# A change to a kernel

A Trainium2 kernel in raw Bass. Each change is traced through the code before it is run; then its result is given, and at the end why.

## The inputs

From the reference program:

~~~python
D_MODEL = 1024
BATCH = 1
SEQ = 512
DEPTH = 1
HG_HEADS = 4
HG_DIM = 128
HG_WIDTH = HG_HEADS * HG_DIM
HG_CHUNK = 64
AT_HEADS = 8
AT_KV_GROUPS = 2
AT_HEAD_DIM = 64
AT_WIDTH = AT_HEADS * AT_HEAD_DIM
AT_KV_WIDTH = AT_KV_GROUPS * AT_HEAD_DIM
Q_LORA = 256
IDX_HEADS = 8
IDX_DIM = 64
TOPK_MAX = 256
Q_BLOCK = 128
REL_BUCKETS = 32
REL_MAX_DIST = 128
D_FF = 4 * D_MODEL
EPS = 1e-6
IN_WIDTHS = (HG_WIDTH, HG_WIDTH, HG_WIDTH, HG_WIDTH,
             Q_LORA, AT_KV_WIDTH, AT_KV_WIDTH,
             IDX_DIM, IDX_HEADS,
             D_MODEL, D_MODEL)
IN_COLS = sum(IN_WIDTHS)
kernel_name = "hybrid_hgrn2_dsa_gated_block"
_drawn_inputs = setup_inputs
def setup_inputs(seed: int = 0) -> dict:
    key = jax.random.key(seed)
    ks = jax.random.split(key, 20)
    f32 = jnp.float32
    def w(k, shape, fan_in):
        return jax.random.normal(k, shape, f32) * (fan_in ** -0.5)
    def gain(k, shape):
        return 1.0 + 0.02 * jax.random.normal(k, shape, f32)
    return {
        "x": jax.random.normal(ks[0], (BATCH, SEQ, D_MODEL), f32),
        "attn_norm_g": gain(ks[1], (DEPTH, D_MODEL)),
        "w_in": w(ks[2], (DEPTH, D_MODEL, IN_COLS), D_MODEL),
        "hgrn_lb_logits": jax.random.normal(ks[3], (DEPTH + 1, HG_WIDTH), f32),
        "hgrn_norm_g": gain(ks[4], (DEPTH, HG_WIDTH)),
        "w_up_hgrn": w(ks[5], (DEPTH, HG_WIDTH, D_MODEL), HG_WIDTH),
        "q_norm_g": gain(ks[6], (DEPTH, Q_LORA)),
        "w_uq": w(ks[7], (DEPTH, Q_LORA, AT_WIDTH), Q_LORA),
        "w_iq": w(ks[8], (DEPTH, Q_LORA, IDX_HEADS * IDX_DIM), Q_LORA),
        "idx_k_norm_g": gain(ks[9], (DEPTH, IDX_DIM)),
        "idx_k_norm_b": 0.02 * jax.random.normal(ks[10], (DEPTH, IDX_DIM), f32),
        "rel_bias": 0.5 * jax.random.normal(ks[11], (REL_BUCKETS, AT_HEADS), f32),
        "w_up_attn": w(ks[12], (DEPTH, AT_WIDTH, D_MODEL), AT_WIDTH),
        "w_o": w(ks[13], (DEPTH, D_MODEL, D_MODEL), D_MODEL),
        "mlp_norm_g": gain(ks[14], (DEPTH, D_MODEL)),
        "w_mlp_in": w(ks[15], (DEPTH, D_MODEL, D_FF), D_MODEL),
        "w_mlp_out": w(ks[16], (DEPTH, D_FF, D_MODEL), D_FF),
        "final_norm_g": gain(ks[17], (D_MODEL,)),
    }
def setup_inputs(seed=0):
    import zlib
    import numpy as np
    out = dict(_drawn_inputs(seed))
    spreads = {}
    factors = {'hgrn_norm_g': 8.0,
     'q_norm_g': 6.429,
     'idx_k_norm_g': 6.682,
     'idx_k_norm_b': 7.197,
     'mlp_norm_g': 3.286,
     'final_norm_g': 2.863}
    for name, (base, spread) in spreads.items():
        noise = np.random.default_rng([zlib.crc32(name.encode()), seed]).standard_normal(out[name].shape)
        drawn = base * np.exp(spread * noise) if base else spread * noise
        out[name] = __import__('jax').numpy.asarray(drawn.astype(out[name].dtype))
    for name, factor in factors.items():
        out[name] = (out[name] * factor).astype(out[name].dtype)
    return out
~~~

## The kernel

This version passes the check below. Parts that the changes do not touch are left out, as marked.

~~~python
from contextlib import ExitStack
import numpy as np
import concourse.bass as bass
from concourse import mybir
F32 = mybir.dt.float32
F32R = mybir.dt.float32r
I32 = mybir.dt.int32
ALU = mybir.AluOpType
ACT = mybir.ActivationFunctionType
AX = mybir.AxisListType
P = 128
T = 512
D = 1024
NT = T // P
KD_ = D // P
HG = 4
HGW = HG * P
C = P
LEVELS = 7
AH, DH = 8, 64
GR = 2
QL = 256
IH = 8
TOPK = 128
BUCKETS = 32
F = 4 * D
EPS = 1e-6
NEG = -1.0e30
FILL = -3.0e38
TAKEN = -3.4e38
SLAB = 1024
SLOTS = 4
AHEAD = 3
PLAN = ([("hf", j) for j in range(4)] + [("hq", j) for j in range(4)] + [("c0", j) for j in range(4)]
# ... lines 35 to 37 left out
NPLAN = len(PLAN)
FB = 512
NFB = F // FB
PER_FB = 8
NSLAB = NPLAN + NFB * PER_FB
AT_SLAB = {k: n for n, k in reversed(list(enumerate(PLAN)))}
K_IDENT, K_MASK, K_RESET, K_CAUSAL = 0, P, P + LEVELS * 64, P + LEVELS * 64 + T
K_FLIP = K_CAUSAL + P
K_COLS = K_FLIP + P
V_ATTN, V_MLP, V_Q, V_HG, V_LB0, V_LB1, V_IKG, V_IKB = 0, 8, 16, 18, 22, 26, 30, 31
V_COLS = 32
PRODUCTS = (1, 7, 4, 5, 6, 3, 2)
WIN = 2 * P
TI = T - P
BT_LEN = P + WIN
def build(nc, x, slabs, vecs, consts, onehot, rel_bias, final_g, out):
    with ExitStack() as ctx:
        at = [0]
        base = 16512
        def place(name, off_kb, cols, dt=F32, rows=P):
            return nc.alloc_sbuf_tensor_at(name, [rows, cols], dt, offset=base + int(off_kb * 1024))
        def sem(name):
            return ctx.enter_context(nc.semaphore(name))
# ... lines 61 to 116 left out
        rt = [place(f"rt{i}", 185 + 2 * i, T) for i in range(2)]
        hv = place("hv", 136, 4 * T)
        br = {"11": place("br11", 88, SLAB), "12": place("br12", 92, SLAB),
              "21": place("br21", 96, SLAB), "22": place("br22", 100, SLAB)}
        acc = {p: place(f"acc{p}", 104 + 4 * i, SLAB) for i, p in enumerate((1, 4, 5, 6, 3))}
        wt1, wt2 = place("wt1", 145, SLAB), place("wt2", 149, SLAB)
        wt4 = place("wt4", 203.5, SLAB)
        sa, sb, sx = place("sa", 189, T), place("sb", 191, T), place("sx", 197.5, T)
# ... lines 125 to 148 left out
        bank = [ctx.enter_context(nc.psum_tensor(f"bank{b}", [P, 512], F32)) for b in range(8)]
        scratch = nc.dram_tensor("bias_rows", [AH, BT_LEN], F32).ap()
        raw_in = [sem(f"raw_in{s}") for s in range(SLOTS)]
        br_in = {k: sem(f"br_in{k}") for k in br}
        hi_done, lo_done, slab_used = sem("hi_done"), sem("lo_done"), sem("slab_used")
        full = [sem(f"full{b}") for b in range(8)]
        free = [sem(f"free{b}") for b in range(8)]
        const_in, fg_in, y_in, out_done = sem("const_in"), sem("fg_in"), sem("y_in"), sem("out_done")
        ident_in, vec_in = sem("ident_in"), sem("vec_in")
        x_in = [sem(f"x_in{t}") for t in range(NT)]
        names = ("sq_done rs_done xn_done hTh_done cqn_done kd_done stat_done mv_done ikn_done wix_done "
                 "cqh_done acc_done causal_done max_done rep_done am_done lbd_done lbs_done lb_done ghg_done "
                 "f_done k_done ln_done scan_done th_done diff_done ex_done xm_done a_zero d0_done d1_done "
                 "e1_done qd_done kk_done ro_done on_done oah_done scr_done bt_in bm_done e_done "
                 "rsum_done obh_done mix_done mxh_done mxl_done hv_done hh_done hl_done fin_done rq_done "
                 "rik_done ry_done rf_done pool_step acc_zero wt_done s_done ah_done al_done mix1_done mix2_done "
                 "mix3_done ymix_done mix4_done mix5_done iqh_done aqh_done kdh_done ikh_done ikl_done")
        S = {n: sem(n) for n in names.split()}
        SQ_X, SQ_CQ, SQ_HG, SQ_Y, SQ_F = 0, NT, 2 * NT, 2 * NT + 4 * HG, 3 * NT + 4 * HG
        side = {n: [] for n in range(NPLAN)}
        uses = [0] * 8
        def take(b):
            uses[b] += 1
            return b, uses[b] - 1
# ... lines 173 to 198 left out
        PRO = 1
        tiles = {n: v if v == "side" else [(b, u + PRO) for b, u in v] for n, v in tiles.items()}
        uses[4:8] = [PRO] * 4
        SIDEB = [4, 5, 6, 7]
        rot = [0]
        def nextb():
            b = SIDEB[rot[0] % 4]
            rot[0] += 1
            return take(b)
# ... lines 208 to 211 left out
        NU = len(units)
        idx_units = [(i, h) for i in (1, 2, 3) for h in range(IH)]
        rounds = TOPK // 8
        def spread(steps, first, last):
            span = last - first + 1
            for q, s in enumerate(steps):
                side[first + q * span // len(steps)].append(s)
        def file(n, *steps):
            side[n].extend(steps)
# ... lines 221 to 232 left out
        L_DIAG = 2
# ... lines 234 to 264 left out
        EARLY = (n_hi + 3, n_iq, n_uq, n_hg + 3)
        need = {"bias_rows": 1, "ikT": 1, "cqT": 2, "kdT": 3, "index": 1, "mul": 2, "diag": 4, "kT": 1, "out": 1, "state": 1,
                "oaT": 4, "flip": 1, "obT": 4}
        BK = {}
# ... lines 269 to 283 left out
        N_TOP = n_top
        mlp_bank = [(b, PRO + proj_use[b] if b < 4 else uses[b]) for b in range(8)]
        assert len({PRO + v for v in proj_use}) == 1
        MLP_K = [4, 0, 5, 6, 7, 1, 2, 3]
        MB = PRO + proj_use[0] + 1
        MB2 = [uses[4 + t] + 1 for t in range(NT)]
# ... lines 290 to 294 left out
        BY_COUNT = seen
        def used_up(n):
            if n in by_count:
                return slab_used, by_count[n]
            b, u = c1_bank if tiles[n] == "side" else tiles[n][-1]
            return full[b], u + 1
        NST = NFB - 1
        WPB = 4 + len(PRODUCTS)
        PBANKS = ((0, 1), (4, 5), (2, 3), (0, 1), (2, 3), (0, 1), (6, 7))
        KEPT = (1, 6)
        USE_B = [4, 4, 3, 3]
        def in_use(m, it):
            return it * USE_B[m] + MB
        def out_use(p, q, it):
            b = PBANKS[p][q]
            return it * USE_B[b] + (MB + {0: 1, 3: 2, 5: 3, 2: 1, 4: 2}[p])
        def product_full(p, q, it):
            b = PBANKS[p][q]
            return full[b], it + (MB2[b - 4] + 1) if p in KEPT else out_use(p, q, it) + 1
        def loop_blocks(eng, body, last):
            with eng.Fori(0, NST, 1) as it:
                body(it)
            last(NST)
        OUT_PARTS = [[slice(0, D)]] * (NT - 1) + [[slice(0, D // 2), slice(D // 2, D)]]
        def W_of(i):
            return (i + 1) * P
        SC_OFF = [0, 128, 384, 768]
        def sc_of(i):
            return sc[:, SC_OFF[i]:SC_OFF[i] + W_of(i)]
        def rows_hi(h):
            return slice(64 * (h % 2), 64 * (h % 2) + 64)
        def rows_lo(h):
            return slice(64 - 64 * (h % 2), 128 - 64 * (h % 2))
        def slab_view(t, s, kt):
            return t[s][:, :].rearrange("p (k c) -> p k c", k=kt)
# ... lines 330 to 339 left out
        hv3 = hv[:, :].rearrange("p (k t) -> p k t", k=4)
        def a_part(r, c):
            return hv3[:, 2 * c:2 * c + 2, 256 * r:256 * r + 256]
        def two(t):
            return t[:, :].rearrange("p (k t) -> p k t", k=2)
# ... lines 345 to 377 left out
        def _(sp):
# ... lines 379 to 382 left out
            def load(n):
                s = n % SLOTS
                if n >= SLOTS:
                    sp.wait_ge(lo_done, n - SLOTS + 1)
                sp.dma_start(raw[s][:, :], slabs[n]).then_inc(raw_in[s], 16)
            def mlp_slab(m, it):
                return slabs[bass.ds(it * PER_FB + (NPLAN + m), 1), :, :].rearrange("a p c -> (a p) c")
            def load_out(it):
                for k, m, after in (("11", 4, WPB - 3), ("12", 6, WPB - 5), ("22", 7, WPB - 1), ("21", 5, WPB)):
                    sp.wait_ge(lo_done, it * WPB + (NPLAN - WPB + after))
                    sp.dma_start(br[k][:, :], mlp_slab(m, it)).then_inc(br_in[k], 16)
# ... lines 394 to 418 left out
            for q, (t, c) in enumerate(parts_out):
                sp.wait_ge(S["fin_done"], q + 1)
                sp.dma_start(out_t[t][:, c], ys3[:, t, c]).then_inc(out_done, 16)
            sp.wait_ge(out_done, 16 * len(parts_out))
        @block.gpsimd
        def _(pool):
            pg = [0]
            def chain(ins):
                pg[0] += 1
                ins.then_inc(S["pool_step"], 1)
                pool.wait_ge(S["pool_step"], pg[0])
            def rsqrt_mean(dst, src, n, width):
                chain(pool.tensor_scalar(dst, src, 1.0 / width, EPS, ALU.mult, ALU.add))
                return pool.tensor_tensor(dst, dst, mhalf[:, 0:n], ALU.pow)
# ... lines 433 to 437 left out
            def do_side(s):
                if s[0] == "prep":
# ... lines 440 to 445 left out
                    mv3 = mv.rearrange("p (t c) -> p t c", c=2)
                    rsqrt_mean(rik, mv3[:, :, 1], NT, 1).then_inc(S["rik_done"], 1)
                if s[0] == "index":
                    _, u, i, h = s
# ... lines 450 to 458 left out
                if s[0] == "attn" and s[1] < NU:
# ... lines 460 to 475 left out
                    pool.tensor_tensor(bm[u % 2][:, far:w], bt3[:, h, WIN - (w - far):WIN], sc_of(i)[:, far:w],
                                       ALU.add).then_inc(S["bm_done"], 1)
            for n in range(NPLAN):
                for s in side[n]:
                    do_side(s)
            b, u = tiles[n_ub + 3][-1]
            pool.wait_ge(full[b], u + 1)
            for p in acc:
                pool.memset(acc[p][:, :], 0.0).then_inc(S["acc_zero"], 1)
            pool.wait_ge(S["sq_done"], SQ_Y + NT)
            chain(rsqrt_mean(rsy, ssy, NT, D))
            pool.tensor_tensor(r2y, rsy, rsy, ALU.mult).then_inc(S["ry_done"], 1)
            def block_(it):
                def arrived(k):
                    pool.wait_ge(br_in[k], it * 16 + 16)
                def stepped(signal, val):
                    pool.wait_ge(S[signal], it * 4 + val)
                arrived("11")
                arrived("12")
                pool.tensor_tensor(wt1[:, :], br["12"][:, :], br["11"][:, :], ALU.subtract).then_inc(S["wt_done"], 1)
                arrived("22")
                stepped("wt_done", 1)
                pool.tensor_tensor(br["12"][:, :], br["22"][:, :], br["12"][:, :], ALU.subtract).then_inc(S["wt_done"], 1)
                stepped("hv_done", 2)
                pool.tensor_tensor(two(sa), a_part(0, 0), a_part(1, 0), ALU.subtract).then_inc(S["s_done"], 1)
                stepped("wt_done", 2)
                pool.tensor_tensor(wt2[:, :], br["22"][:, :], wt1[:, :], ALU.subtract).then_inc(S["wt_done"], 1)
                arrived("21")
                stepped("wt_done", 3)
                pool.tensor_tensor(wt4[:, :], wt2[:, :], br["21"][:, :], ALU.subtract).then_inc(S["wt_done"], 1)
                stepped("hv_done", 4)
                pool.tensor_tensor(two(sb), a_part(1, 0), a_part(1, 1), ALU.add).then_inc(S["s_done"], 1)
                stepped("s_done", 2)
                pool.tensor_tensor(two(sx), two(sb), a_part(0, 0), ALU.subtract).then_inc(S["s_done"], 1)
                stepped("s_done", 3)
                pool.wait_ge(S["al_done"], it * 7 + 2)
                pool.tensor_tensor(two(sa), a_part(0, 1), two(sx), ALU.subtract).then_inc(S["s_done"], 1)
            def last_(it):
                for q in range(2):
                    pool.wait_ge(free[q], out_use(5, q, NST - 1) + 1)
                    pool.wait_ge(free[2 + q], out_use(4, q, NST - 1) + 1)
                pool.tensor_tensor(acc[6][:, :], acc[6][:, :], acc[1][:, :], ALU.add).then_inc(S["mix1_done"], 1)
                pool.tensor_tensor(acc[3][:, :], acc[3][:, :], acc[5][:, :], ALU.add).then_inc(S["mix2_done"], 1)
                pool.wait_ge(S["mix1_done"], 1)
                pool.wait_ge(S["mix2_done"], 1)
                pool.tensor_tensor(acc[3][:, :], acc[3][:, :], acc[6][:, :], ALU.add).then_inc(S["mix3_done"], 1)
                for q in range(2):
                    pool.wait_ge(free[4 + q], MB2[q] + 1)
                pool.tensor_tensor(acc[4][:, :], wt1[:, :], acc[4][:, :], ALU.subtract).then_inc(S["mix4_done"], 1)
                pool.tensor_tensor(acc[5][:, :], wt1[:, :], acc[5][:, :], ALU.add).then_inc(S["mix5_done"], 1)
            loop_blocks(pool, block_, last_)
            for t in range(NT):
                pool.wait_ge(S["sq_done"], SQ_F + NT + t + 1)
                c = slice(t, t + 1)
                chain(pool.tensor_tensor(ssf[:, c], ssf[:, c], ssg[:, c], ALU.add))
                rsqrt_mean(rsf[:, c], ssf[:, c], 1, D).then_inc(S["rf_done"], 1)
        @block.scalar
        def _(act):
            def hi(n):
                s = n % SLOTS
                act.wait_ge(raw_in[s], 16 * (n // SLOTS + 1))
                if n >= SLOTS:
                    act.wait_ge(*used_up(n - SLOTS))
                act.copy(whi[s][:, :], raw[s][:, :]).then_inc(hi_done, 1)
            def wait_full(bu):
                act.wait_ge(full[bu[0]], bu[1] + 1)
            squares = [0]
            def square(src, width, acc):
                if squares[0]:
                    act.wait_ge(S["sq_done"], squares[0])
                squares[0] += 1
                act.activation(junk[:, 0:width], src, ACT.Square, accum_out=acc).then_inc(S["sq_done"], 1)
            for t in range(NT):
                act.wait_ge(x_in[t], 16)
# ... lines 550 to 559 left out
            hi(2)
            def copy_out(dst, bu, signal, **kw):
                wait_full(bu)
                act.activation(dst, bank[bu[0]][:, :], kw.pop("func", ACT.Copy), **kw).then_inc(S[signal], 1)
            def evict(n):
                kind, j = PLAN[n]
# ... lines 566 to 582 left out
                if kind in ("iq", "uq"):
# ... lines 584 to 587 left out
                    for q, (b, u) in enumerate(tiles[n]):
                        wait_full((b, u))
                        for h in (2 * q, 2 * q + 1):
                            act.activation(dst[h][rows_hi(h), :], bank[b][rows_hi(h), 0:w], ACT.Copy,
                                           scale=scale).then_inc(S[signal], 1)
                if kind == "hq":
                    b, u = tiles[n][0]
# ... lines 595 to 604 left out
                if kind == "ga":
                    b, u = tiles[n][0]
                    wait_full((b, u))
                    if j == 0:
                        act.wait_ge(S["acc_done"], len(idx_units))
                        act.wait_ge(S["scr_done"], 16)
                    act.activation(tha3[:, j, :], bank[b][:, :], ACT.Tanh, scale=0.5).then_inc(free[b], 1)
# ... lines 612 to 715 left out
            def out_squares(c):
                b, u = BK["out", c][0]
                act.wait_ge(free[b], u + 1)
                for h in range(HG):
                    q = HG * c + h
                    square(hO3[:, c, h * P:(h + 1) * P], P, sso[:, q:q + 1])
# ... lines 722 to 738 left out
            def hi_in(m, it):
                s = (NPLAN + m) % SLOTS
                act.wait_ge(raw_in[s], it * 16 + 16 * ((NPLAN + m) // SLOTS + 1))
                act.copy(whi[s][:, :], raw[s][:, :]).then_inc(hi_done, 1)
            def hi_out(k, it):
                s = (NPLAN + 4 + k) % SLOTS
                act.copy(whi[s][:, :], w_src[k][:, :]).then_inc(hi_done, 1)
            def relu(m, it):
                act.wait_ge(full[m], in_use(m, it) + 1)
                if m >= 2:
                    act.wait_ge(S["hv_done"], it * 4 + (m - 1))
                act.activation(rt[m % 2][:, :], bank[m][:, :], ACT.Relu).then_inc(free[m], 1)
            def a_hi(k, it, signal, val):
                act.wait_ge(S[signal], it * 4 + val)
                act.activation(two(ah[k]), a_src[k], ACT.Copy).then_inc(S["ah_done"], 1)
            def block_(it):
                act.wait_ge(full[7], it + MB2[3])
                hi_in(3, it)
                relu(0, it)
                act.wait_ge(br_in["11"], it * 16 + 16)
                hi_out(0, it)
                relu(1, it)
                act.wait_ge(S["wt_done"], it * 4 + 2)
                hi_out(1, it)
                a_hi(0, it, "hv_done", 2)
                relu(2, it)
                act.wait_ge(S["wt_done"], it * 4 + 4)
                hi_out(2, it)
                a_hi(1, it, "s_done", 1)
                relu(3, it)
                hi_out(3, it)
                a_hi(2, it, "hv_done", 4)
                act.wait_ge(*product_full(0, 1, it))
                hi_out(4, it)
                a_hi(3, it, "s_done", 2)
                act.wait_ge(*product_full(1, 1, it))
                hi_out(5, it)
                a_hi(4, it, "s_done", 3)
                act.wait_ge(*product_full(2, 1, it))
                hi_out(6, it)
                a_hi(5, it, "s_done", 4)
                a_hi(6, it, "hv_done", 4)
                act.wait_ge(*product_full(4, 1, it))
                hi_in(0, it + 1)
                act.wait_ge(*product_full(5, 1, it))
                hi_in(1, it + 1)
                act.wait_ge(*product_full(6, 1, it))
                hi_in(2, it + 1)
            def last_(it):
                for m in range(4):
                    if m == 0:
                        hi_in(3, it)
                    else:
                        act.wait_ge(full[m - 1], in_use(m - 1, it) + 1)
                        k = m - 1
                        act.wait_ge(br_in[w_last_in[k]], it * 16 + 16)
                        s = (NPLAN + 4 + k) % SLOTS
                        act.copy(whi[s][:, :], w_last[k][:, :]).then_inc(hi_done, 1)
                    relu(m, it)
                    act.wait_ge(S["hv_done"], it * 4 + (m + 1))
                    act.activation(hh3[:, m, :], hv3[:, m, :], ACT.Copy).then_inc(S["hh_done"], 1)
                act.wait_ge(br_in[w_last_in[3]], it * 16 + 16)
                s = (NPLAN + 7) % SLOTS
                act.copy(whi[s][:, :], w_last[3][:, :]).then_inc(hi_done, 1)
            loop_blocks(act, block_, last_)
            for t in range(NT):
                act.wait_ge(free[4 + t], MB2[t] + 2)
                square(y3[:, t, 0:512], 512, ssf[:, t:t + 1])
            for t in range(NT):
                act.wait_ge(free[t], in_use(t, NST) + 2)
                square(y3[:, t, 512:D], 512, ssg[:, t:t + 1])
        @block.vector
        def _(dve):
            def lo(n):
                s = n % SLOTS
                dve.wait_ge(hi_done, n + 1)
                dve.tensor_tensor(wlo[s][:, :], raw[s][:, :], whi[s][:, :].bitcast(F32),
                                  ALU.subtract).then_inc(lo_done, 1)
            def wait_full(bu):
                dve.wait_ge(full[bu[0]], bu[1] + 1)
# ... lines 819 to 824 left out
            dve.tensor_tensor(lbd, vec[:, V_LB0:V_LB0 + 4], vec[:, V_LB1:V_LB1 + 4],
                              ALU.subtract).then_inc(S["lbd_done"], 1)
            dve.tensor_scalar(ghg, vec[:, V_HG:V_HG + 4], 0.5, None, ALU.mult).then_inc(S["ghg_done"], 1)
            def lo_scaled(dst, bu, scale, hi_ap, hi_sem, val):
                dve.wait_ge(S[hi_sem], val)
                dve.scalar_tensor_tensor(out=dst, in0=bank[bu[0]][:, :], scalar=scale, in1=hi_ap.bitcast(F32),
                                         op0=ALU.mult, op1=ALU.subtract).then_inc(free[bu[0]], 1)
            for k in range(KD_):
                lo_scaled(hTl3[:, k, :], (k, 0), vec[:, V_ATTN + k:V_ATTN + k + 1], hTh3[:, k, :], "hTh_done", k + 1)
            lo(1)
            dve.wait_ge(S["lbs_done"], 1)
            dve.tensor_scalar(oml, lb, -1.0, 1.0, ALU.mult, ALU.add).then_inc(S["lb_done"], 1)
            lo(2)
            def evict(n):
                kind, j = PLAN[n]
                if kind == "hf":
# ... lines 841 to 843 left out
                    dve.wait_ge(S["lb_done"], 1)
                    dve.tensor_scalar(f, f, oml[:, j:j + 1], lb[:, j:j + 1], ALU.mult, ALU.add).then_inc(S["f_done"], 1)
                    dve.wait_ge(S["f_done"], j + 1)
                    dve.tensor_scalar(k, f, -1.0, 1.0, ALU.mult, ALU.add).then_inc(S["k_done"], 1)
                if kind in ("iq", "uq"):
                    dst, w, scale, hi_sem = ((iqs_h, TI, 1.0, "iqh_done") if kind == "iq" else
                                             (aqs_h, T, DH ** -0.5, "aqh_done"))
                    if kind == "iq":
                        dve.wait_ge(S["ikh_done"], 1)
                        dve.tensor_tensor(ikl[:, :], ikd[:, :], ikh[:, :].bitcast(F32),
                                          ALU.subtract).then_inc(S["ikl_done"], 1)
                    for q, (b, u) in enumerate(tiles[n]):
                        dve.wait_ge(S[hi_sem], 2 * q + 2)
# ... lines 857 to 861 left out
                if kind == "hg" and j == 3:
                    for t, (b, u) in enumerate(tiles[n]):
                        dve.wait_ge(S["th_done"], t + 1)
                        dve.scalar_tensor_tensor(out=hSG3[:, t, :], in0=hSG3[:, t, :], scalar=1.0, in1=bank[b][:, :],
                                                 op0=ALU.add, op1=ALU.mult).then_inc(free[b], 1)
                if kind == "ua":
                    for q, (b, u) in enumerate(tiles[n]):
# ... lines 869 to 900 left out
            def do_side(s):
# ... lines 902 to 975 left out
                if k == "diff":
                    l = s[1]
                    B, H = 2 << l, 1 << l
# ... lines 979 to 986 left out
                if k == "mul":
                    l = s[1]
                    B, H = 2 << l, 1 << l
# ... lines 990 to 999 left out
                if k == "put":
                    l = s[1]
                    B, H = 2 << l, 1 << l
# ... lines 1003 to 1065 left out
                if k == "attn":
                    u = s[1]
                    bq, btp, bv = BK[s]
                    if u < NU:
# ... lines 1070 to 1075 left out
                        dve.tensor_tensor_reduce(tt[u % 3][:, 0:w], bank[bq[0]][:, 0:w], bm[u % 2][:, 0:w], -1.0,
                                                 3.4e38, ALU.add, ALU.min, nmx[:, u:u + 1]).then_inc(free[bq[0]], 1)
                    if bv is not None:
                        v = u - 3
# ... lines 1080 to 1088 left out
                if k == "obT":
                    for q in range(4):
                        b, u = BK[s][q]
                        dve.wait_ge(S["obh_done"], q + 1)
                        dve.tensor_tensor(obl3[:, q, :], bank[b][:, :], obh3[:, q, :].bitcast(F32),
                                          ALU.subtract).then_inc(free[b], 1)
            for n in range(NPLAN):
                first = [s for s in side[n] if s[0] in ("mul", "put")]
# ... lines 1097 to 1109 left out
            def final(t):
                dve.wait_ge(S["rf_done"], t + 1)
                for c in OUT_PARTS[t]:
                    dve.scalar_tensor_tensor(out=ys3[:, t, c], in0=y3[:, t, c], scalar=rsf[:, t:t + 1], in1=fg[:, c],
                                             op0=ALU.mult, op1=ALU.mult).then_inc(S["fin_done"], 1)
            def lo_op(q, src, it):
                s = (NPLAN + q) % SLOTS
                dve.wait_ge(hi_done, it * WPB + (NPLAN + q + 1))
                dve.tensor_tensor(wlo[s][:, :], src[:, :], whi[s][:, :].bitcast(F32), ALU.subtract).then_inc(lo_done, 1)
            def lo_in(m, it):
                lo_op(m, raw[(NPLAN + m) % SLOTS], it)
            def lo_out(k, it):
                lo_op(4 + k, w_src[k], it)
            def square_relu(m, it):
                dve.wait_ge(free[m], in_use(m, it) + 1)
                r_ = rt[m % 2][:, :]
                dve.tensor_tensor(hv3[:, m, :], r_, r_, ALU.mult).then_inc(S["hv_done"], 1)
            def a_lo(k, it):
                dve.wait_ge(S["ah_done"], it * 7 + (k + 1))
                dve.tensor_tensor(two(al[k]), a_src[k], two(ah[k]).bitcast(F32), ALU.subtract).then_inc(S["al_done"], 1)
            def gather(p, it):
                for q in range(2):
                    b = PBANKS[p][q]
                    dve.wait_ge(*product_full(p, q, it))
                    a_ = acc[PRODUCTS[p]][:, q * T:(q + 1) * T]
                    dve.tensor_tensor(a_, bank[b][:, :], a_, ALU.add).then_inc(free[b], 1)
            def block_(it):
                lo_in(3, it)
                square_relu(0, it)
                lo_out(0, it)
                square_relu(1, it)
                lo_out(1, it)
                a_lo(0, it)
                square_relu(2, it)
                lo_out(2, it)
                a_lo(1, it)
                square_relu(3, it)
                lo_out(3, it)
                a_lo(2, it)
                gather(0, it)
                a_lo(3, it)
                lo_out(4, it)
                a_lo(4, it)
                lo_out(5, it)
                gather(2, it)
                a_lo(5, it)
                a_lo(6, it)
                lo_out(6, it)
                gather(3, it)
                gather(4, it)
                lo_in(0, it + 1)
                gather(5, it)
                lo_in(1, it + 1)
                lo_in(2, it + 1)
            def add_y(t, half, src):
                yy = y3[:, t, half * 512:(half + 1) * 512]
                return dve.scalar_tensor_tensor(out=yy, in0=src, scalar=r2y[:, t:t + 1], in1=yy, op0=ALU.mult, op1=ALU.add)
            def last_(it):
                def w_lo(k):
                    lo_op(4 + k, w_last[k], it)
                def h_lo(m):
                    dve.wait_ge(S["hh_done"], m + 1)
                    dve.tensor_tensor(hl3[:, m, :], hv3[:, m, :], hh3[:, m, :].bitcast(F32),
                                      ALU.subtract).then_inc(S["hl_done"], 1)
                lo_in(3, it)
                dve.wait_ge(S["ry_done"], 1)
                for q in range(2):
                    dve.wait_ge(*product_full(6, q, NST - 1))
                    add_y(q, 0, bank[6 + q][:, :]).then_inc(free[6 + q], 1)
                    dve.wait_ge(free[6 + q], MB2[2 + q] + 1)
                    add_y(q, 0, acc[1][:, q * T:(q + 1) * T]).then_inc(S["ymix_done"], 1)
                dve.wait_ge(S["mix1_done"], 1)
                for q in range(2):
                    dve.wait_ge(*product_full(1, q, NST - 1))
                    dve.tensor_tensor(wt1[:, q * T:(q + 1) * T], bank[4 + q][:, :], acc[6][:, q * T:(q + 1) * T],
                                      ALU.add).then_inc(free[4 + q], 1)
                square_relu(0, it)
                h_lo(0)
                w_lo(0)
                square_relu(1, it)
                h_lo(1)
                w_lo(1)
                dve.wait_ge(S["mix3_done"], 1)
                for q in range(2):
                    add_y(q, 1, acc[3][:, q * T:(q + 1) * T]).then_inc(S["ymix_done"], 1)
                square_relu(2, it)
                h_lo(2)
                w_lo(2)
                for signal, half, p in (("mix4_done", 0, 4), ("mix5_done", 1, 5)):
                    dve.wait_ge(S[signal], 1)
                    for q in range(2):
                        add_y(2 + q, half, acc[p][:, q * T:(q + 1) * T]).then_inc(S["ymix_done"], 1)
                square_relu(3, it)
                h_lo(3)
                w_lo(3)
                dve.wait_ge(S["ymix_done"], 8)
                for half in range(2):
                    for t in range(NT):
                        if half == 0:
                            b = 4 + t
                            dve.wait_ge(full[b], MB2[t] + NST + 1)
                        else:
                            b = t
                            dve.wait_ge(full[b], in_use(t, it) + 2)
                        add_y(t, half, bank[b][:, :]).then_inc(free[b], 1)
                        if half == 1 and t:
                            final(t - 1)
            dve.wait_ge(fg_in, 16)
            loop_blocks(dve, block_, last_)
            final(NT - 1)
        @block.tensor
        def _(pe):
            def wait_free(bu):
                if bu[1]:
                    pe.wait_ge(free[bu[0]], bu[1])
            def three(dst, lh, ll, rh, rl, start, stop):
                pe.matmul(dst, lh, rh, start=start, stop=False)
                pe.matmul(dst, lh, rl, start=False, stop=False)
                return pe.matmul(dst, ll, rh, start=False, stop=stop)
            def transposes(dst_bu, srcs):
                wait_free(dst_bu)
                for q, src in enumerate(srcs):
                    last = pe.transpose(bank[dst_bu[0]][:, q * P:(q + 1) * P], src, ident)
                last.then_inc(full[dst_bu[0]], 1)
# ... lines 1234 to 1254 left out
            def feature_tile(bu, hi_, lo_, wh, wl, kt, c0, split_of=None, t0=0):
                b = bu[0]
                wait_free(bu)
                for k in range(kt):
                    if split_of is not None:
                        pe.wait_ge(free[split_of[k][0]], split_of[k][1] + 1)
                    ins = three(bank[b][:, 0:T - t0], wh[:, k, c0:c0 + P], wl[:, k, c0:c0 + P], hi_[:, k, t0:T],
                                lo_[:, k, t0:T], k == 0, k == kt - 1)
                return ins.then_inc(full[b], 1)
# ... lines 1264 to 1298 left out
            def do_side(s):
# ... lines 1300 to 1335 left out
                if k == "mul":
                    l = s[1]
                    B, H = 2 << l, 1 << l
# ... lines 1339 to 1455 left out
            def hidden(m, it):
                s = (NPLAN + m) % SLOTS
                wh, wl = slab_view(whi, s, KD_), slab_view(wlo, s, KD_)
                pe.wait_ge(lo_done, it * WPB + (NPLAN + m + 1))
                pe.wait_ge(free[m], in_use(m, it))
                for q, k in enumerate(MLP_K):
                    if m == 0:
                        pe.wait_ge(free[k], mlp_bank[k][1] + 1)
                    ins = three(bank[m][:, :], wh[:, k, :], wl[:, k, :], hTh3[:, k, :], hTl3[:, k, :],
                                q == 0, q == KD_ - 1)
                ins.then_inc(full[m], 1)
            def block_(it, begin=False, end=False):
                for m in range(4):
                    hidden(m, it)
                for p in range(len(PRODUCTS)):
                    s = (NPLAN + 4 + p) % SLOTS
                    wh, wl = slab_view(whi, s, 2), slab_view(wlo, s, 2)
                    kept = p in KEPT
                    pe.wait_ge(lo_done, it * WPB + (NPLAN + 4 + p + 1))
                    pe.wait_ge(S["al_done"], it * 7 + (p + 1))
                    for q in range(2):
                        b = PBANKS[p][q]
                        if not kept:
                            pe.wait_ge(free[b], out_use(p, q, it))
                        elif begin:
                            pe.wait_ge(free[b], MB2[b - 4])
                        for kk in range(2):
                            ins = three(bank[b][:, :], two(ah[p])[:, kk, q * P:(q + 1) * P],
                                        two(al[p])[:, kk, q * P:(q + 1) * P], wh[:, kk, :], wl[:, kk, :],
                                        (begin or not kept) and kk == 0, (end or not kept) and kk == 1)
                        ins.then_inc(full[b], 1)
            def last_(it):
                for m in range(4):
                    hidden(m, it)
                for m in range(4, PER_FB):
                    s = (NPLAN + m) % SLOTS
                    wh, wl = slab_view(whi, s, 2), slab_view(wlo, s, 2)
                    first, k0 = m % 2 == 0, 2 * (m % 2)
                    pe.wait_ge(lo_done, it * WPB + (NPLAN + m + 1))
                    for t in range(NT):
                        b = 4 + t if m < 6 else t
                        for kk in range(2):
                            k = k0 + kk
                            if m < 6 and t == 0:
                                pe.wait_ge(S["hl_done"], k + 1)
                            if first and kk == 0:
                                pe.wait_ge(free[b], MB2[t] + 1 if m < 6 else in_use(t, it) + 1)
                            ins = three(bank[b][:, :], hh3[:, k, t * P:(t + 1) * P], hl3[:, k, t * P:(t + 1) * P],
                                        wh[:, kk, :], wl[:, kk, :], first and kk == 0, k == 3)
                            if k == 3:
                                ins.then_inc(full[b], 1)
# ... lines 1507 to 1516 left out
        half, width = 1 << l, 2 << l
# ... lines 1518 to 1531 left out
def kernel(x, attn_norm_g, w_in, hgrn_lb_logits, hgrn_norm_g, w_up_hgrn, q_norm_g, w_uq, w_iq, idx_k_norm_g,
# ... lines 1533 to 1535 left out
    A = np.ascontiguousarray
    def slab(w):
        k, c = w.shape[0] // P, w.shape[1]
        s = np.asarray(w).reshape(k, P, c).transpose(1, 0, 2).reshape(P, k * c)
        return s if k * c == SLAB else np.pad(s, ((0, 0), (0, SLAB - k * c)))
# ... lines 1541 to 1567 left out
    def cols(v):
        return np.asarray(v).reshape(-1, P).T
    lbl = np.asarray(hgrn_lb_logits)
    two = lambda v: np.concatenate([np.asarray(v)[0]] * 2).reshape(1, P).T
# ... lines 1572 to 1577 left out
    args = [nc.dram_tensor(n, a.shape, mybir.dt.from_np(a.dtype), kind="ExternalInput").ap() for n, a in arrays.items()]
    out = nc.dram_tensor("out", (1, T, D), F32, kind="ExternalOutput").ap()
# ... lines 1580 to 1583 left out
~~~

## The check

Each version is built for the chip and then run in the instruction-level simulator with its race detector on. The run must end, and the outputs must be finite and agree with the reference within bounds. A version can fail by a data race, a semaphore race, a deadlock, NaN or inf, wrong values, a read of memory that it has not written, or a refusal by the build. The simulator fills memory that was never written with NaN and refuses most reads of bytes that still belong to an earlier tile. The race detector takes semaphore waits and drains, with what follows from them, as order. Queue order serves between TensorE's matmuls and transposes, except in the row-tile case below; on another engine it does not order a compute instruction's write after an earlier compute instruction's read, whatever the distance. It also counts as data races, when nothing orders them, two engines on one PSUM bank and 32-partition quadrant, reads included; two matmuls from different row tiles of one tiling mode into one bank and quadrant; and two Pool instructions in which different Q7 cores both read or both write the same 16 partitions, the cores being counted from each operand's start partition. A wait on an engine's compute instruction covers its earlier compute instructions. Most reads of SBUF or PSUM bytes last written under another tensor's name are refused, padding included.

## Change 1, to the kernel above

~~~diff
--- before.py
+++ after.py
@@ -161,8 +161,7 @@
                  "f_done k_done ln_done scan_done th_done diff_done ex_done xm_done a_zero d0_done d1_done "
                  "e1_done qd_done kk_done ro_done on_done oah_done scr_done bt_in bm_done e_done "
                  "rsum_done obh_done mix_done mxh_done mxl_done hv_done hh_done hl_done fin_done rq_done "
-                 "rik_done ry_done rf_done pool_step acc_zero wt_done s_done ah_done al_done mix1_done mix2_done "
-                 "mix3_done ymix_done mix4_done mix5_done iqh_done aqh_done kdh_done ikh_done ikl_done")
+                 "rik_done ry_done rf_done pool_step acc_zero wt_done s_done ah_done al_done ymix_done mix_step iqh_done aqh_done kdh_done ikh_done ikl_done")
         S = {n: sem(n) for n in names.split()}
         SQ_X, SQ_CQ, SQ_HG, SQ_Y, SQ_F = 0, NT, 2 * NT, 2 * NT + 4 * HG, 3 * NT + 4 * HG
         side = {n: [] for n in range(NPLAN)}
@@ -485,45 +484,6 @@
             pool.wait_ge(S["sq_done"], SQ_Y + NT)
             chain(rsqrt_mean(rsy, ssy, NT, D))
             pool.tensor_tensor(r2y, rsy, rsy, ALU.mult).then_inc(S["ry_done"], 1)
-            def block_(it):
-                def arrived(k):
-                    pool.wait_ge(br_in[k], it * 16 + 16)
-                def stepped(signal, val):
-                    pool.wait_ge(S[signal], it * 4 + val)
-                arrived("11")
-                arrived("12")
-                pool.tensor_tensor(wt1[:, :], br["12"][:, :], br["11"][:, :], ALU.subtract).then_inc(S["wt_done"], 1)
-                arrived("22")
-                stepped("wt_done", 1)
-                pool.tensor_tensor(br["12"][:, :], br["22"][:, :], br["12"][:, :], ALU.subtract).then_inc(S["wt_done"], 1)
-                stepped("hv_done", 2)
-                pool.tensor_tensor(two(sa), a_part(0, 0), a_part(1, 0), ALU.subtract).then_inc(S["s_done"], 1)
-                stepped("wt_done", 2)
-                pool.tensor_tensor(wt2[:, :], br["22"][:, :], wt1[:, :], ALU.subtract).then_inc(S["wt_done"], 1)
-                arrived("21")
-                stepped("wt_done", 3)
-                pool.tensor_tensor(wt4[:, :], wt2[:, :], br["21"][:, :], ALU.subtract).then_inc(S["wt_done"], 1)
-                stepped("hv_done", 4)
-                pool.tensor_tensor(two(sb), a_part(1, 0), a_part(1, 1), ALU.add).then_inc(S["s_done"], 1)
-                stepped("s_done", 2)
-                pool.tensor_tensor(two(sx), two(sb), a_part(0, 0), ALU.subtract).then_inc(S["s_done"], 1)
-                stepped("s_done", 3)
-                pool.wait_ge(S["al_done"], it * 7 + 2)
-                pool.tensor_tensor(two(sa), a_part(0, 1), two(sx), ALU.subtract).then_inc(S["s_done"], 1)
-            def last_(it):
-                for q in range(2):
-                    pool.wait_ge(free[q], out_use(5, q, NST - 1) + 1)
-                    pool.wait_ge(free[2 + q], out_use(4, q, NST - 1) + 1)
-                pool.tensor_tensor(acc[6][:, :], acc[6][:, :], acc[1][:, :], ALU.add).then_inc(S["mix1_done"], 1)
-                pool.tensor_tensor(acc[3][:, :], acc[3][:, :], acc[5][:, :], ALU.add).then_inc(S["mix2_done"], 1)
-                pool.wait_ge(S["mix1_done"], 1)
-                pool.wait_ge(S["mix2_done"], 1)
-                pool.tensor_tensor(acc[3][:, :], acc[3][:, :], acc[6][:, :], ALU.add).then_inc(S["mix3_done"], 1)
-                for q in range(2):
-                    pool.wait_ge(free[4 + q], MB2[q] + 1)
-                pool.tensor_tensor(acc[4][:, :], wt1[:, :], acc[4][:, :], ALU.subtract).then_inc(S["mix4_done"], 1)
-                pool.tensor_tensor(acc[5][:, :], wt1[:, :], acc[5][:, :], ALU.add).then_inc(S["mix5_done"], 1)
-            loop_blocks(pool, block_, last_)
             for t in range(NT):
                 pool.wait_ge(S["sq_done"], SQ_F + NT + t + 1)
                 c = slice(t, t + 1)
@@ -745,9 +705,9 @@
                 act.copy(whi[s][:, :], w_src[k][:, :]).then_inc(hi_done, 1)
             def relu(m, it):
                 act.wait_ge(full[m], in_use(m, it) + 1)
-                if m >= 2:
-                    act.wait_ge(S["hv_done"], it * 4 + (m - 1))
                 act.activation(rt[m % 2][:, :], bank[m][:, :], ACT.Relu).then_inc(free[m], 1)
+                act.wait_ge(free[m], in_use(m, it) + 1)
+                act.activation(hv3[:, m, :], rt[m % 2][:, :], ACT.Square).then_inc(S["hv_done"], 1)
             def a_hi(k, it, signal, val):
                 act.wait_ge(S[signal], it * 4 + val)
                 act.activation(two(ah[k]), a_src[k], ACT.Copy).then_inc(S["ah_done"], 1)
@@ -768,15 +728,15 @@
                 relu(3, it)
                 hi_out(3, it)
                 a_hi(2, it, "hv_done", 4)
+                a_hi(3, it, "s_done", 2)
                 act.wait_ge(*product_full(0, 1, it))
                 hi_out(4, it)
-                a_hi(3, it, "s_done", 2)
+                a_hi(4, it, "s_done", 3)
                 act.wait_ge(*product_full(1, 1, it))
                 hi_out(5, it)
-                a_hi(4, it, "s_done", 3)
+                a_hi(5, it, "s_done", 4)
                 act.wait_ge(*product_full(2, 1, it))
                 hi_out(6, it)
-                a_hi(5, it, "s_done", 4)
                 a_hi(6, it, "hv_done", 4)
                 act.wait_ge(*product_full(4, 1, it))
                 hi_in(0, it + 1)
@@ -1120,10 +1080,18 @@
                 lo_op(m, raw[(NPLAN + m) % SLOTS], it)
             def lo_out(k, it):
                 lo_op(4 + k, w_src[k], it)
-            def square_relu(m, it):
-                dve.wait_ge(free[m], in_use(m, it) + 1)
-                r_ = rt[m % 2][:, :]
-                dve.tensor_tensor(hv3[:, m, :], r_, r_, ALU.mult).then_inc(S["hv_done"], 1)
+            def w_sum(out_, a_, b_, after, it):
+                if after:
+                    dve.wait_ge(S["wt_done"], it * 4 + after)
+                dve.tensor_tensor(out_[:, :], a_[:, :], b_[:, :], ALU.subtract).then_inc(S["wt_done"], 1)
+            def arrived(k, it):
+                dve.wait_ge(br_in[k], it * 16 + 16)
+            def s_sum(out_, a_, b_, op, it, hv_count=0, after=0):
+                if hv_count:
+                    dve.wait_ge(S["hv_done"], it * 4 + hv_count)
+                if after:
+                    dve.wait_ge(S["s_done"], it * 4 + after)
+                dve.tensor_tensor(two(out_), a_, b_, op).then_inc(S["s_done"], 1)
             def a_lo(k, it):
                 dve.wait_ge(S["ah_done"], it * 7 + (k + 1))
                 dve.tensor_tensor(two(al[k]), a_src[k], two(ah[k]).bitcast(F32), ALU.subtract).then_inc(S["al_done"], 1)
@@ -1135,24 +1103,33 @@
                     dve.tensor_tensor(a_, bank[b][:, :], a_, ALU.add).then_inc(free[b], 1)
             def block_(it):
                 lo_in(3, it)
-                square_relu(0, it)
+                arrived("11", it)
+                arrived("12", it)
+                w_sum(wt1, br["12"], br["11"], 0, it)
                 lo_out(0, it)
-                square_relu(1, it)
+                arrived("22", it)
+                w_sum(br["12"], br["22"], br["12"], 1, it)
+                s_sum(sa, a_part(0, 0), a_part(1, 0), ALU.subtract, it, 2)
+                a_lo(0, it)
                 lo_out(1, it)
-                a_lo(0, it)
-                square_relu(2, it)
+                w_sum(wt2, br["22"], wt1, 2, it)
+                arrived("21", it)
+                w_sum(wt4, wt2, br["21"], 3, it)
+                a_lo(1, it)
                 lo_out(2, it)
-                a_lo(1, it)
-                square_relu(3, it)
+                s_sum(sb, a_part(1, 0), a_part(1, 1), ALU.add, it, 4)
+                s_sum(sx, two(sb), a_part(0, 0), ALU.subtract, it, 0, 2)
+                a_lo(2, it)
                 lo_out(3, it)
-                a_lo(2, it)
+                a_lo(3, it)
                 gather(0, it)
-                a_lo(3, it)
+                dve.wait_ge(S["al_done"], it * 7 + 2)
+                s_sum(sa, a_part(0, 1), two(sx), ALU.subtract, it, 0, 3)
+                a_lo(4, it)
                 lo_out(4, it)
-                a_lo(4, it)
                 lo_out(5, it)
+                a_lo(5, it)
                 gather(2, it)
-                a_lo(5, it)
                 a_lo(6, it)
                 lo_out(6, it)
                 gather(3, it)
@@ -1171,35 +1148,43 @@
                     dve.wait_ge(S["hh_done"], m + 1)
                     dve.tensor_tensor(hl3[:, m, :], hv3[:, m, :], hh3[:, m, :].bitcast(F32),
                                       ALU.subtract).then_inc(S["hl_done"], 1)
+                def mix(out_, a_, b_, op, after):
+                    if after:
+                        dve.wait_ge(S["mix_step"], after)
+                    dve.tensor_tensor(out_[:, :], a_[:, :], b_[:, :], op).then_inc(S["mix_step"], 1)
                 lo_in(3, it)
                 dve.wait_ge(S["ry_done"], 1)
                 for q in range(2):
                     dve.wait_ge(*product_full(6, q, NST - 1))
                     add_y(q, 0, bank[6 + q][:, :]).then_inc(free[6 + q], 1)
+                for q in range(2):
+                    dve.wait_ge(free[q], out_use(5, q, NST - 1) + 1)
+                    dve.wait_ge(free[2 + q], out_use(4, q, NST - 1) + 1)
+                mix(acc[6], acc[6], acc[1], ALU.add, 0)
+                mix(acc[3], acc[3], acc[5], ALU.add, 0)
+                for q in range(2):
                     dve.wait_ge(free[6 + q], MB2[2 + q] + 1)
                     add_y(q, 0, acc[1][:, q * T:(q + 1) * T]).then_inc(S["ymix_done"], 1)
-                dve.wait_ge(S["mix1_done"], 1)
+                w_lo(0)
+                h_lo(0)
+                dve.wait_ge(S["mix_step"], 1)
                 for q in range(2):
                     dve.wait_ge(*product_full(1, q, NST - 1))
                     dve.tensor_tensor(wt1[:, q * T:(q + 1) * T], bank[4 + q][:, :], acc[6][:, q * T:(q + 1) * T],
                                       ALU.add).then_inc(free[4 + q], 1)
-                square_relu(0, it)
-                h_lo(0)
-                w_lo(0)
-                square_relu(1, it)
+                mix(acc[3], acc[3], acc[6], ALU.add, 2)
+                for q in range(2):
+                    dve.wait_ge(free[4 + q], MB2[q] + 1)
+                mix(acc[4], wt1, acc[4], ALU.subtract, 0)
+                mix(acc[5], wt1, acc[5], ALU.add, 0)
+                w_lo(1)
                 h_lo(1)
-                w_lo(1)
-                dve.wait_ge(S["mix3_done"], 1)
-                for q in range(2):
-                    add_y(q, 1, acc[3][:, q * T:(q + 1) * T]).then_inc(S["ymix_done"], 1)
-                square_relu(2, it)
+                for half, r_, p, after in ((1, 0, 3, 3), (0, 2, 4, 4), (1, 2, 5, 5)):
+                    dve.wait_ge(S["mix_step"], after)
+                    for q in range(2):
+                        add_y(r_ + q, half, acc[p][:, q * T:(q + 1) * T]).then_inc(S["ymix_done"], 1)
                 h_lo(2)
                 w_lo(2)
-                for signal, half, p in (("mix4_done", 0, 4), ("mix5_done", 1, 5)):
-                    dve.wait_ge(S[signal], 1)
-                    for q in range(2):
-                        add_y(2 + q, half, acc[p][:, q * T:(q + 1) * T]).then_inc(S["ymix_done"], 1)
-                square_relu(3, it)
                 h_lo(3)
                 w_lo(3)
                 dve.wait_ge(S["ymix_done"], 8)
~~~

### Trace

1. Hunks in order.
 - Names: `mix1_done`..`mix5_done` go; `mix_step` comes.
 - Pool: `block_`, `last_` and its loop go, with waits on `br_in`, `wt_done`, `hv_done`, `s_done`, `al_done`, `free[0..5]` and `mix1/2_done`.
 - ACT `relu`: the wait on `hv_done` goes. It now waits `free[m]` and writes `hv3[:, m, :]` by Square.
 - ACT `block_`: `a_hi(3)`, `a_hi(4)`, `a_hi(5)` each move ahead of one `product_full` wait.
 - DVE helpers: `w_sum`, `arrived`, `s_sum` replace `square_relu`.
 - DVE `block_`: sums interleaved; `a_lo(3)` is before `gather(0)`, `a_lo(5)` before `gather(2)`.
 - DVE `last_`: five `mix` steps, `w_lo`/`h_lo` order changed.

2. Does any printed line still use a removed name? `mix1_done` and `mix3_done` waits in DVE `last_` and the `mix4/5` loop are replaced. The other printed lines name none; some lines are left out.

3. `rt[m % 2]`: relu(2) overwrites rt[0], read by Square(0) on the same ACT, which queue order does not protect. In `block_`, `a_hi(0, it, "hv_done", 2)` precedes relu(2), so `hv_done >= 4it+2` completes Squares 0 and 1; relu(3) is covered too. Next trip's relu(0) and relu(1) follow `a_hi(2, it, "hv_done", 4)`. In `last_`, each m waits `hv_done, it * 4 + (m + 1)`. The removed wait is replaced everywhere. The Square's read of rt follows `free[m] >= in_use+1`, the relu's own increment; bank m's next increment needs a product that PE writes only after that value, so no other increment meets it.

4. `hv` overwritten by ACT on trip it+1: who still reads? Readers are `s_sum`, `a_lo` and `a_hi`. Square(0) follows `full[0]` of hidden(0, it+1), behind PE's product 6 of trip it, which waited `al_done >= 7it+7`. That covers all a_lo, the earlier DVE sums, and through `ah_done` all a_hi. Closed. Readers within the trip: sa waits hv 2 and uses features 0 and 1 only; sb waits hv 4; sx and the last sa follow it.

5. DVE weight sums, trip 0 values: wt_done 1 (wt1), wait 1 then 2 (br12), wait 2 then 3 (wt2), wait 3 then 4 (wt4). The in-place br12 write follows wt1's read by that wait. Is trip it's wt1 write ordered after the reads of wt1 on trip it-1? `load_out` gives br11 after WPB-3 = 8, so lo_done reaches lo_out(3) of the prior trip; `arrived("11")` carries that order to DVE, covering lo_out(3), the wt2 sum and, through hi_done, hi_out(3). br22 waits for 10, which is lo_out(5), so wt2 and wt4 (sources whose definitions are left out, apparently k = 4 and 2) are covered. The reloads of br wait lo_done from the same DVE, so they follow the sums as well.

6. First trip: may DVE write wt1 before older tenants at 145 KB finish? Pool's barrier on `sq_done` is gone for these writes. DVE first runs `lo_in(3)`, which waits on hi_in(3), behind `full[7] >= MB2[3]` and behind ACT's earlier work. That puts it after the bank-7 transposes before the MLP. sa waits for hv, later still. The overlay layout is partly left out; nothing printed conflicts.

7. s sums: sa(1), sb(2), sx wait 2 (3), sa wait 3 (4). The second sa write must follow a_hi(1) and a_lo(1): `dve.wait_ge(S["al_done"], it * 7 + 2)` holds it, and a_lo(1) waited for ah_done 2. Next trip's sa follows hv_done 4it+6, hence PE after al_done 7it+7. sb and sx are behind the same chain.

8. Moved a_hi. Could ah[3] share storage with ah[0], read by product 0? The list is left out. The old order put product_full(2,1) before a_hi(6) with no wait for product 3, so a rotation of three would already race on 6 against 3. With four buffers a_hi(4), a_hi(5) and a_hi(6) need products 0, 1 and 2; the new order waits for exactly these ahead of each. An irregular list cannot be excluded. The al writes follow ah_done, so the same waits serve them.

9. Deadlock walk, middle trip. DVE wt1; ACT relu(0), hi_out(0), relu(1); DVE lo_out(0), br12 (wt_done 2); ACT hi_out(1), a_hi(0); DVE sa, a_lo(0), lo_out(1), wt2, wt4. ACT relu(2) needs hidden(2) only; hi_out(2) has wt_done 4; a_hi(1) has s_done 1; DVE a_lo(1), lo_out(2). ACT relu(3) gives hv 4; hi_out(3), a_hi(2); DVE sb, sx, a_lo(2), lo_out(3). ACT a_hi(3); DVE a_lo(3), gather(0) after product 0, then sa(4). ACT product 0, hi_out(4), a_hi(4); DVE a_lo(4), lo_out(4). Product 1 needs al_done 2 and its lo_out, both met, so hi_out(5), a_hi(5); lo_out(5), a_lo(5), gather(2). Product 2 full gives hi_out(6), a_hi(6); a_lo(6), lo_out(6). Product 3 takes banks 0/1 after gather(0); product 4 takes 2/3 after gather(2). No cycle. The lo_done sequence is unchanged in order.

10. `last_`, NST = 7. Waits on free[0..3] for gathers 5 and 4 order all earlier DVE work, so mix 1 reads finished acc6 and acc1. Steps: acc6 (1), acc3+=acc5 (2), acc3+=acc6 after 2 (3), acc4 (4), acc5 (5). wt1's write follows mix_step 1 and, by the gather waits, every old wt1 read. mixes 4 and 5 wait `free[4 + q], MB2[q] + 1`, the wt1 writes. acc5's overwrite follows its read by mix 2 through the wait for 2. The add_y waits 3, 4, 5 pair with (half 1, rows 0-1, acc3), (half 0, rows 2-3, acc4), (half 1, rows 2-3, acc5), as before. ymix totals 2+6 = 8. The y rows 0-1 half 0 add waits for `free[6 + q]`.

11. ACT in `last_` no longer waits for DVE's squares, so hh can be written before the mixes. Does hh share bytes with acc or wt? Its place is left out. hidden(0, 7) already follows gather(5) and all products, so ah/al-type storage is finished. w_lo(0) before h_lo(0): ACT makes hh(0) then hi for w_last[0], both without DVE; w_lo(1) likewise follows relu(1) only. PE's m=4 needs banks 4..7 free, given by the wt1 and first add_y instructions ahead. No cycle.

12. Legality: Square is an ACT function already used in fp32 SBUF to SBUF; the DVE sums have SBUF inputs starting at partition 0, same shapes as on Pool. The signs and operand order match the old lines, so values hold.

13. No printed fault remains. The riskiest new access is DVE's second write of `sa`, closed by the al_done wait; next is relu's rt reuse, closed by a_hi(0)'s hv_done 2. The remaining doubt is unseen overlays (ah rotation, hh, wt1 on the first trip). The forecast is a pass.

Verdict before the run: it passes the check (chance of passing: 80 in 100).

### Result

The version failed with a data race.

~~~text
RaceCondition: Single-core race (core 0)
READ(acc1_127) without proper synchronization with prior op WRITE(acc1_127) which is Pool instruction #81, but this READ is only synchronized with Pool instructions through #80.
Prior Instruction I-543 :  PL Memset wait:S[full3]>=16 out=[dt.float32@acc1_127_set:[[1024, 128], [1, 1024]]] mode=Const constant=0  update:S[acc_zero]++1
Current Instruction I-2668 : DVE TensorTensor wait:S[full0]>=R[DVE_tmp_2665] out=[dt.float32@acc1_127_set:[[1024, 128], [1, 512]]] in=[dt.float32@bank0_set:[[512, 128], [1, 512]], dt.float32@acc1_127_set:[[1024, 128], [1, 512]]] op=AluOpType.add  update:S[free0]++1
~~~

## Trying a fix

The message pairs Pool's #81, I-543, the zeroing memset of `acc1_127` with `acc_zero`++1, with DVE's I-2668, a `gather(0, it)` half that adds bank 0 into acc[1]. DVE's order with Pool ends at #80. Before the change, Pool made `wt_done` and `s_done` after its five memsets; DVE waited on ACT's and PE's work behind those sums, so the zeros were ordered indirectly. Deleting Pool's `loop_blocks(pool, block_, last_)` removed that path. `gather` waits only for the product, and DVE first waits for Pool through `ry_done` in `last_`. Gathers 2, 3, 4 and 5 have the same gap on the other acc tiles. A repair must order all five memsets before the gathers that read their tiles. One wait ahead of DVE's loop serves every gather and also orders Pool's older tile uses before DVE's new sums.

~~~diff
--- before.py
+++ after.py
@@ -1201,4 +1201,5 @@
                             final(t - 1)
             dve.wait_ge(fg_in, 16)
+            dve.wait_ge(S["acc_zero"], len(acc))
             loop_blocks(dve, block_, last_)
             final(NT - 1)
~~~

Each of the five memsets adds one to `acc_zero`, so a wait for `len(acc)` reaches the last and covers the earlier ones. They wait for `full[3]` of a plan tile, not for DVE's MLP loop, so no cycle should arise. The count assumes that no left-out line raises `acc_zero`. The main risk is a second fault that this race hid, in the moved `a_hi` copies, the unseen overlays or the final mixes. Chance of passing: 80 in 100.

The patched version passed the check.

The run confirms that the wait on `acc_zero` orders the memsets before the gathers; nothing was run on a chip. It cures the fault. It also holds DVE's first weight sums behind the memsets, which the reported race does not call for; for that race a wait ahead of the first `gather` would do, but that version was not run. "DVE first waits for Pool through `ry_done`" is false: the order through #80 shows earlier ones, and `ry_done` is the first printed wait that covers the memsets. Pool's older uses were not tested alone.

## Why change 1 failed

A wait on an engine's compute instruction covers its earlier compute instructions, so Pool's sums once carried the memsets' order to DVE through ACT, by `hi_done` and `ah_done`. No printed line waited on `acc_zero` itself.

The Trainium skill's architecture overview calls unsynchronised access by independent engines a real hazard. A late memset could erase or mix with partial sums. A lead in time is no guarantee.

The trace in hindsight. Step 6 came closest: it asked about older tenants of `wt1` and noted that "Pool's barrier on `sq_done` is gone", but put the question for `wt1`, then `sa`, and never for `acc`. Step 10 then took "mix 1 reads finished acc6 and acc1" from DVE's own gathers, leaving aside who first filled those accumulators.

No step visited `pool.memset(acc[p][:, :], 0.0).then_inc(S["acc_zero"], 1)`, which stands a few lines above the removed Pool code. A list of the waits on `acc_zero`, empty in the printed lines, would have raised the question.

Step 13's "No printed fault remains" is therefore false. The recounted semaphore values in steps 5, 7, 8 and 10 hold.

To carry over. When instructions move off an engine, list that engine's remaining earlier reads and writes and find, for each, the wait that now orders the next conflicting access on another engine. The moved instructions' semaphores may have carried that order unnoticed, as they did here for the `acc` memsets.
